# A change to a kernel

A Trainium2 kernel in raw Bass. Each change is traced through the code before it is run; then its result is given, and at the end why.

## The inputs

From the reference program:

~~~python
D_MODEL = 1024
BATCH = 1
SEQ = 256
DEPTH = 2
CHUNK = 64
N_MIXERS = 2
POOL_WINDOWS = (2, 4, 8, 16)
POOL_GROUPS = len(POOL_WINDOWS)
POOL_GW = D_MODEL // POOL_GROUPS
N_HEADS = 16
HEAD_DIM = D_MODEL // N_HEADS
LEFT_CHUNKS = 8
BAND_CHUNKS = LEFT_CHUNKS + 1
BAND = BAND_CHUNKS * CHUNK
REL_CLIP = 256
D_FF = 2816
CONV_W = 3
N_A = (DEPTH + 1) // 2
N_B = DEPTH // 2
EPS = 1e-6
DEPTH_2 = 1
RET_HEADS = 8
RET_DK = 64
RET_DV = 128
RET_CHUNK = 128
ROPE_BASE = 10000.0
SB_HEADS = 8
SB_DH = 64
SB_BLOCK = 128
PEER_HEADS = 8
N_KEYS = 128
N_EXPERTS = N_KEYS * N_KEYS
PEER_TOPK = 16
PEER_DKEY = 256
PEER_CHUNK = 128
RET_QK = RET_HEADS * RET_DK
RET_V = RET_HEADS * RET_DV
SB_W = SB_HEADS * SB_DH
IN_SIZES = (RET_QK, RET_QK, RET_V, RET_V, SB_W, SB_W, SB_W, D_MODEL, D_MODEL)
IN_WIDTH = sum(IN_SIZES)
_drawn_inputs = setup_inputs
def setup_inputs(seed=0):
    out = dict(first_inputs(seed))
    for name, value in second_inputs(seed + 1).items():
        if name != "x":
            out[name + "_2"] = value
    return out
def setup_inputs(seed=0):
    import zlib
    import numpy as np
    out = dict(_drawn_inputs(seed))
    spreads = {}
    factors = {'attn_q_norm': 8.0,
     'attn_k_norm': 8.0,
     'attn_rel_bias': 3.495,
     'ffn_conv_b': 3.16,
     'norm_attn_2': 3.824,
     'ret_q_norm_2': 7.126,
     'ret_k_norm_2': 7.228,
     'ret_group_norm_2': 20.917,
     'sb_q_norm_2': 32.76,
     'sb_k_norm_2': 30.467,
     'norm_ffn_2': 28.128}
    for name, (base, spread) in spreads.items():
        noise = np.random.default_rng([zlib.crc32(name.encode()), seed]).standard_normal(out[name].shape)
        drawn = base * np.exp(spread * noise) if base else spread * noise
        out[name] = __import__('jax').numpy.asarray(drawn.astype(out[name].dtype))
    for name, factor in factors.items():
        out[name] = (out[name] * factor).astype(out[name].dtype)
    return out
~~~

## The kernel

This version passes the check below. Parts that the changes do not touch are left out, as marked.

~~~python
import math
from contextlib import ExitStack
import numpy as np
import concourse.bass as bass
from concourse import mybir
F = mybir.dt.float32
R = mybir.dt.float32r
U32 = mybir.dt.uint32
B16 = mybir.dt.bfloat16
ALU = mybir.AluOpType
ACT = mybir.ActivationFunctionType
AX = mybir.AxisListType.X
T = 256
D = 1024
KD = D // 128
# ... lines 16 to 22 left out
_PARAMS = [("mix_norm0", 8), ("mix_norm1", 8), ("ffn_norm0", 8), ("ffn_norm1", 8), ("pool_b", 8),
           ("pool_scale", 8), ("attn_q_norm", 1), ("attn_k_norm", 1), ("conv0", 66), ("conv1", 66),
# ... lines 25 to 39 left out
def _order():
    names = [("pool", 0), ("pool", 1)]
    def ffn(l):
        names.extend([(f"gate{l}", 0), (f"val{l}", 0), (f"gate{l}", 1)])
        for j in range(1, JF):
            names.append((f"val{l}", j))
            if j < JF - 1:
                names.append((f"gate{l}", j + 1))
            if j < JF - 2:
# ... lines 49 to 55 stand in the diff
    names.extend(("sqk", k) for k in range(8))
    names.extend(("sv", k) for k in range(4))
    names.extend(("rqk", k) for k in range(8))
    for name in ("rv", "rg", "ga", "gb"):
        names.extend((name, k) for k in range(8))
    names.extend(("sbbr", k) for k in range(4))
# ... lines 62 to 65 left out
            names.append(("wout", m - 1))
    names.extend([("rbr", 7), ("wout", 5), ("wout", 6), ("wout", 7)])
    names.extend(("pq", k) for k in range(16))
    names.extend(("u", k) for k in range(128))
    names.extend(("w", k) for k in range(128))
    return names
ORDER = _order()
N_BLOCKS = len(ORDER)
AT = {name: b for b, name in enumerate(ORDER)}
ENTRY = [0, AT["gate0", 0], AT["qk", 0], AT["gate1", 0], AT["sqk", 0], AT["pq", 0]]
GAIN = ["mix_norm0", "ffn_norm0", "mix_norm1", "ffn_norm1", "norm_attn_2", "norm_ffn_2"]
SECOND = [b + 1 for b in ENTRY[1:]]
ATT, MIX, PQ, UP, WP = AT["qk", 0], AT["sqk", 0], AT["pq", 0], AT["u", 0], AT["w", 0]
NQUAD = T // 4
ROUTED = 42
QUAD = [ROUTED + 13 * i // 10 for i in range(NQUAD)]
QUAD_AT = {c: i for i, c in enumerate(QUAD)}
def low_on_pool(b):
    return PQ + 5 <= b < UP + ROUTED + 2
LOW = []
_made = [0, 0]
# ... lines 87 to 94 stand in the diff
    _made[high_on_pool(_b)] += 1
# ... lines 96 to 110 stand in the diff
RBR_SLOT = {57: 0, 58: 1, 60: 2, 62: 3, 64: 4, 66: 5, 68: 6, 69: 7}
EXP_SLOT = {21: 0, 38: 1}
def tokens_before(c):
    return 4 * meets_before(c)
def tmg_of(c):
# ... lines 116 to 118 left out
def c128(i):
    return slice(128 * i, 128 * i + 128)
def head_rows(a):
    return slice(64 * a, 64 * a + 64)
SPANS = ((0, 128), (128, 384))
TURN_SLOT = {27: 0, 42: 1}
def build(nc, wall, par, con, xt, rel, keys, out):
    ctx = ExitStack()
    with ctx:
        def sb(name, shape, dt=F, where=None):
            return (where or ctx).enter_context(nc.sbuf_tensor(name, shape, dt))
        def sem(name):
            return ctx.enter_context(nc.semaphore(name))
# ... lines 132 to 135 left out
        PAR, COM = sb("PAR", [128, NPAR]), sb("COM", [128, NCOMMON])
        NHALF, ONEC = sb("NHALF", [128, 2, 8]), sb("ONEC", [128, 1])
        RN = sb("RN", [128, T])
        SM = [sb(f"SM{i}", [128, 2]) for i in range(3)]
        bank = [ctx.enter_context(nc.psum_tensor(f"ps{i}", [128, 512], F)) for i in range(8)]
        IDENT, ONE = COM[:, 0:128], COM[:, 128:129]
# ... lines 142 to 152 left out
        NR = [sb(f"NR{i}", [128, 8, 2, 8], F, early) for i in range(3)]
# ... lines 154 to 160 left out
        with ExitStack() as ph:
            B = sb("B", [128, 16, 384], F, ph)
            Q, K = sb("Q", [128, KD, T], F, ph), sb("K", [128, KD, T], F, ph)
            VN = sb("VN", [128, 2, D], F, ph)
            SS, PT = sb("SS", [128, 16, 384], F, ph), sb("PT", [128, 16, 384], F, ph)
            MX, NM, SE, RC = (sb(n, [128, 32], F, ph) for n in ("MX", "NM", "SE", "RC"))
# ... lines 167 to 172 stand in the diff
            CS, SN = sb("CS", [128, 2, 64], F, ph), sb("SN", [128, 2, 64], F, ph)
            CG, SG = (sb(n, [128, 2, 2, 64], F, ph) for n in ("CG", "SG"))
            SEL1 = sb("SEL1", [8, 512], F, ph)
            DEC = sb("DEC", [128, 8, 384], F, ph)
            RQ, RK, SQ, SK = (sb(n, [128, 4, T], F, ph) for n in ("RQ", "RK", "SQ", "SK"))
# ... lines 178 to 223 left out
        assert top // T > ROUTED
        d_x = [sem(f"d_x{i}") for i in range(4)]
        d_raw = [sem(f"d_raw{i}") for i in range(NRAW)]
        d_rel = [sem(f"d_rel{i}") for i in range(4)]
        d_dec = [sem(f"d_dec{i}") for i in range(4)]
        d_par, d_con, d_win, d_mid, d_iota, d_key, d_out = (sem(n) for n in (
            "d_par", "d_con", "d_win", "d_mid", "d_iota", "d_key", "d_out"))
        s_blk, s_hi, s_hip, s_lo, s_lop = (sem(n) for n in ("s_blk", "s_hi", "s_hip", "s_lo", "s_lop"))
        s_x, s_hh, s_hl, s_sq, s_sum, s_n1, s_ms, s_pw, s_iv, s_bc, s_rn, s_acc = (sem(n) for n in (
            "s_x", "s_hh", "s_hl", "s_sq", "s_sum", "s_n1", "s_ms", "s_pw", "s_iv", "s_bc", "s_rn", "s_acc"))
        s_const, s_bs, s_xb, s_pn, s_pm = (sem(n) for n in ("s_const", "s_bs", "s_xb", "s_pn", "s_pm"))
        s_v0, s_a1, s_v1, s_cv, s_silu, s_srn, s_v3, s_gh, s_gl = (sem(n) for n in (
            "s_v0", "s_a1", "s_v1", "s_cv", "s_silu", "s_srn", "s_v3", "s_gh", "s_gl"))
        s_ev, s_evn, s_hsum, s_hms, s_hpow, s_hinv, s_htr, s_hrt, s_hsel, s_hfin = (sem(n) for n in (
# ... lines 238 to 245 stand in the diff
            "s_tab", "s_rc", "s_rs", "s_rr", "s_u1", "s_ud", "s_u2", "s_uy", "s_u3", "s_uc", "s_uq", "s_ug", "s_rth", "s_rtl"))
        s_rgs, s_gas, s_gbs, s_sbm, s_rp = (sem(n) for n in ("s_rgs", "s_gas", "s_gbs", "s_sbm", "s_rp"))
        s_xin, s_xn, s_qt, s_pqk, s_scm, s_sc, s_route, s_gt, s_rtr = (sem(n) for n in (
            "s_xin", "s_xn", "s_qt", "s_pqk", "s_scm", "s_sc", "s_route", "s_gt", "s_rtr"))
        s_oh, s_pd, s_pp, s_bt, s_mm, s_mc, s_gel, s_tmg, s_xo = (sem(n) for n in (
# ... lines 251 to 254 left out
        def low(eng, b):
# ... lines 256 to 258 left out
            ins = eng.tensor_tensor(wl, RAW[:, b % NRAW, :], wh.bitcast(F), ALU.subtract)
            ins.then_inc(s_lop if LOW[b][0] else s_lo, 1)
        def sync_program(sp):
            sp.dma_start(PAR[:, :], par).then_inc(d_par, 16)
            for k in range(4):
                two = slice(2 * k, 2 * k + 2)
                sp.dma_start(XT[:, two, :], xt[:, two, :]).then_inc(d_x[k], 16)
            sp.dma_start(COM[:, :], con[:, 0:NCOMMON]).then_inc(d_con, 16)
            for b in range(N_BLOCKS):
# ... lines 268 to 272 left out
                if b == ATT + 5:
                    sp.wait_ge(s_x, 16)
                if ATT + 7 <= b < ATT + 23 and (b - ATT - 7) % 4 == 0:
                    g = (b - ATT - 7) // 4
                    sp.dma_start(B[:, 4 * g:4 * g + 4, :], rel[:, 4 * g:4 * g + 4, :]).then_inc(d_rel[g], 16)
                if b == MIX + 5:
# ... lines 279 to 298 left out
        def pool_program(pool):
# ... lines 300 to 302 left out
            def group_power(g):
                pool.wait_ge(s_nms, g + 1)
                pool.tensor_tensor(NR[0][:, g], NR[1][:, g], NHALF[:, :, :], ALU.pow).then_inc(s_npw, 1)
# ... lines 306 to 308 left out
            def high(b):
                pool.wait_ge(d_raw[b % NRAW], 16 * (b // NRAW + 1))
                pool.wait_ge(s_blk, b - NSPLIT + 1)
                pool.tensor_copy(WH[:, b % NSPLIT, :], RAW[:, b % NRAW, :]).then_inc(s_hip, 1)
            def second(r):
                high(ENTRY[r] + 1)
# ... lines 315 to 323 left out
            def ffn(l):
                for j in range(JF):
                    q = JF * l + j
                    pool.wait_ge(s_silu, q + 1)
                    pool.tensor_tensor(FS[:, j % 2, :], FS[:, j % 2, :], RN[:, :], ALU.mult).then_inc(s_srn, 1)
# ... lines 329 to 339 stand in the diff
            second(4)
            for n in range(3, 70):
                high(MIX + n + 2)
                if n == 5:
                    power(4)
                if n in (5, 8, 20):
                    group_power({5: 4, 8: 5, 20: 7}[n])
                for m in range(4):
# ... lines 348 to 351 left out
                    elif u == 5:
# ... lines 353 to 356 left out
            for b in range(PQ + 3, WP):
                low_if_mine(b + 2)
                if high_on_pool(b + 2):
                    high(b + 2)
        def scalar_program(act):
            def high(b):
                act.wait_ge(d_raw[b % NRAW], 16 * (b // NRAW + 1))
                if b >= NSPLIT:
                    act.wait_ge(s_blk, b - NSPLIT + 1)
                act.activation(WH[:, b % NSPLIT, :], RAW[:, b % NRAW, :], ACT.Copy).then_inc(s_hi, 1)
            def enter(r):
                b0 = ENTRY[r]
# ... lines 369 to 372 left out
                for m in range(KD):
# ... lines 374 to 379 left out
                    act.activation(HH[:, m, :], XT[:, m, :], ACT.Identity, scale=par_col(GAIN[r], m)).then_inc(s_hh, 1)
# ... lines 381 to 407 left out
            for k in range(4):
                act.wait_ge(s_blk, k // 2 + 1)
                act.activation(ZN[:, k % 2, 512 * (k // 2):512 * (k // 2) + 512], bank[k][:, :], ACT.Copy,
                               scale=SM[0][:, k % 2:k % 2 + 1]).then_inc(s_pn, 1)
            enter(1)
            def ffn(l):
                def conv_now(j):
                    act.wait_ge(s_v0, JF * l + j + 1)
                    act.activation(FC[:, j % 2, :], FG[:, j % 2, :], ACT.Identity, bias=par_col(f"conv_b{l}", j),
                                   scale=par_col(f"conv{l}", 44 + j)).then_inc(s_a1, 1)
# ... lines 418 to 420 left out
                def product_high(j):
                    if j >= 3:
                        act.wait_ge(s_blk, AT[f"out{l}", j - 3] + 1)
                    act.wait_ge(s_v3, JF * l + j + 1)
                    act.activation(FH[:, j % 3, :], FP[:, j % 2, :], ACT.Copy).then_inc(s_gh, 1)
                conv_now(0)
                high(ENTRY[1 + 2 * l] + 5)
# ... lines 428 to 430 left out
                for j in range(1, JF - 1):
                    if j > 1:
                        high(AT[f"val{l}", j] + 2)
                    high(AT[f"gate{l}", j + 1] + 2)
                    silu(j)
                    high(AT[f"gate{l}", j + 1] + 3)
# ... lines 437 to 439 left out
                high(AT[f"out{l}", JF - 1])
                product_high(JF - 1)
                high(AT[f"out{l}", JF - 1] + 1)
            def natural(dst, c, two, b):
                act.wait_ge(s_blk, b + 1)
                for t_ in range(2):
                    act.activation(dst[:, t_, 512 * c:512 * c + 512], bank[two[t_]][:, :], ACT.Identity,
                                   scale=SM[0][:, t_:t_ + 1]).then_inc(s_evn, 1)
            ffn(0)
            enter(2)
            def group_squares(g, squares):
                act.wait_ge(s_blk, (ATT if g < 4 else MIX) + NAT_LAST[g] + 1)
                if g >= 2:
                    act.wait_ge(s_nred, g - 1)
                for t_ in range(2):
# ... lines 455 to 463 stand in the diff
                    o, src = dst[:, 2 * i:2 * i + 2, :].rearrange("p k t -> p (k t)"), bank[NTR_BANK[g][i]][:, :]
                    if gain is None:
                        act.activation(o, src, ACT.Copy).then_inc(s_nev, 1)
                    else:
                        act.activation(o, src, ACT.Copy, scale=par_col(gain)).then_inc(s_nev, 1)
            def exps(m):
                act.wait_ge(s_neg, m + 1)
                for i, (lo, hi) in enumerate(SPANS):
                    for a in range(2):
                        c, h = 4 * m + 2 * i + a, 2 * m + a
                        act.activation(SS[:, h, lo:hi], SS[:, h, lo:hi], ACT.Exp, bias=NM[:, c:c + 1],
                                       accum_out=SE[:, c:c + 1]).then_inc(s_exp, 1)
            def weights_copied(m):
# ... lines 477 to 511 stand in the diff
            ffn(1)
            enter(4)
            def stick_copied(m):
                if m >= 2:
                    act.wait_ge(s_zv, m - 1)
                for a in range(2):
                    act.wait_ge(s_z, 2 * m + a + 1)
                    act.activation(ZS[:, m % 2, 384 * a:384 * a + 384], bank[Z_BANK[m][a]][:, 0:384], ACT.Copy,
                                   scale=0.125).then_inc(s_zc, 1)
# ... lines 521 to 523 left out
            def stick_softplus(two):
                for m in two:
                    act.wait_ge(s_zb, m + 1)
                    act.activation(LS[:, m % 2, :], LS[:, m % 2, :], ACT.Exp, scale=-1.0).then_inc(s_zx, 1)
                for m in two:
# ... lines 529 to 533 left out
            def stick_high(m):
                act.wait_ge(s_zv, m + 1)
                act.activation(SBH[:, m, :], bank[Z_BANK[m][0]][:, 0:T], ACT.Copy).then_inc(s_sbh, 1)
            def retention_copied(m):
# ... lines 538 to 540 left out
                act.activation(LS[:, m % 2, 0:512], bank[2][:, :], ACT.Copy).then_inc(s_uy, 1)
            def retention_centred(m):
                act.wait_ge(s_u3, m + 1)
                act.activation(LS[:, m % 2, 0:512], bank[3][:, :], ACT.Copy).then_inc(s_uc, 1)
            def retention_high(m):
                for a in range(2):
                    h = 2 * m + a
                    act.wait_ge(s_ug, h + 1)
                    act.activation(RTH[:, h, :], LS[:, m % 2, T * a:T * a + T], ACT.Copy).then_inc(s_rth, 1)
            for n in range(3, 71):
# ... lines 551 to 596 left out
                if n in RBR_SLOT:
                    m = RBR_SLOT[n]
                    if m >= 3:
                        act.wait_ge(s_blk, AT["wout", m - 3] + 1)
                    act.wait_ge(s_rp, m + 1)
                    act.activation(MH[:, m % 3, :], RP[:, m % 2, :], ACT.Copy).then_inc(s_gh, 1)
            enter(5)
            def scores_copied(q4):
                for t_ in range(2):
                    act.wait_ge(s_scm, 2 * q4 + t_ + 1)
                    act.activation(SC[t_][:, 4 * q4:4 * q4 + 4, :],
                                   bank[7 - t_][:, :].rearrange("p (a b) -> p a b", b=128), ACT.Copy).then_inc(s_sc, 1)
# ... lines 609 to 611 left out
            def gelu(c):
                n = tokens_before(c)
                act.wait_ge(s_blk, UP + c + 1)
# ... lines 615 to 623 left out
            def met(i, n):
                act.wait_ge(s_mm, i + 1)
                src = bank[7 - i % 2][:, :].rearrange("p (t c) -> p c t", t=4)
                act.activation(BIG3[:, n:128, 4 * i:4 * i + 4], src[:, n:128, :], ACT.Copy).then_inc(s_mc, 1)
            def weighted(i):
# ... lines 629 to 631 left out
                for t in range(4):
                    j = 4 * i + t
                    ins = act.activation(ONEH[:, i % 2, 3, t // 2, :, t % 2], OH2[:, i % 2, t // 2, :, t % 2], ACT.Copy,
                                         scale=RB3[:, j:j + 1])
# ... lines 636 to 640 left out
            for m in range(KD):
                if m < KD - 1:
                    act.wait_ge(s_pqk, m + 1)
                else:
                    act.wait_ge(s_blk, PQ + 16)
                act.wait_ge(s_xn, m + 1)
                act.activation(HH[:, m, :], XT[:, m, :], ACT.Copy).then_inc(s_hh, 1)
# ... lines 648 to 661 left out
            def activations_high(c):
                if c >= 2:
                    act.wait_ge(s_blk, WP + c - 1)
                act.activation(GH[:, c % 2, :], BIG3[:, c, :], ACT.Copy).then_inc(s_gh, 1)
# ... lines 666 to 671 left out
        def tensor_program(pe):
            def mm(o, l, r, start, stop):
                return pe.matmul(o, l, r, start=start, stop=stop, skip_group_check=True)
# ... lines 675 to 690 left out
            def block(b, o, hi=HH, lo=HL, per_k=None, half=None, done_k=None):
                wait_low(pe, b)
                project(b, o, hi, lo, KD, 0, per_k, half, done_k).then_inc(s_blk, 1)
            def accumulate(b, hi, lo, first=False, free=None, at=0):
# ... lines 695 to 700 left out
                ins.then_inc(s_blk, 1)
            def accumulate_last(b, ops, made, first=0):
                wait_low(pe, b)
                pe.wait_ge(*made[0])
                for i, m0, n in ((0, 0, 4), (1, 0, 2), (0, 4, 2), (1, 2, 2), (0, 6, 2), (1, 4, 2), (1, 6, 2)):
                    s = (b + i) % NSPLIT
                    if i and m0 == 0:
                        wait_low(pe, b + 1)
                        pe.wait_ge(*made[1])
                    for m in range(m0, m0 + n):
                        ins = mm3(acc(m, first), WH[:, s, c128(m)], WL[:, s, c128(m)], *ops[i], False, i == 1)
                    if m == 7:
                        ins.then_inc(s_blk, 1)
                    elif i:
                        ins.then_inc(s_acc, 1)
            def natural(b, kb, two, per_k=None):
# ... lines 717 to 725 left out
                ins.then_inc(s_blk, 1)
            def norm_sum(r, o):
                pe.wait_ge(s_sum, 4 * r + 4)
                mm(o[:, 0:1], SQN[:, 0, c128(0)], ONE, True, True)
                mm(o[:, 1:2], SQN[:, 0, c128(1)], ONE, True, True).then_inc(s_n1, 1)
            def norm_spread(r, o):
                pe.wait_ge(s_iv, 4 * r + 4)
                mm(o[:, c128(0)], SM[0][:, 0:1].to_broadcast([128, 128]), IDENT, True, True)
                mm(o[:, c128(1)], SM[0][:, 1:2].to_broadcast([128, 128]), IDENT, True, True).then_inc(s_bc, 1)
# ... lines 735 to 744 left out
            for half in range(2):
# ... lines 746 to 755 left out
                ins.then_inc(s_blk, 1)
            pe.wait_ge(d_win, 16)
            for m in range(KD):
# ... lines 759 to 761 left out
                mm(o[:, 0:T], ZN[:, 0, c128(m)], WIN[:, g, 0:T], True, False)
                mm(o[:, 128:T], ZN[:, 1, c128(m)], WIN[:, g, T:384], False, True).then_inc(s_pm, 1)
            enter(1)
            def ffn(l):
                base = JF * l
                def out_block(j):
                    pe.wait_ge(s_gl, base + j + 1)
                    accumulate(AT[f"out{l}", j], FH[:, j % 3, :], FL[:, j % 3, :], j == 0)
                for j in range(1, JF):
                    if j >= 2:
                        pe.wait_ge(s_v3, base + j - 1)
                    block(AT[f"val{l}", j], bank[5 + 2 * (j % 2)][:, 0:T])
                    if j < JF - 1:
                        pe.wait_ge(s_v0, base + j)
                        block(AT[f"gate{l}", j + 1], bank[4 + 2 * ((j + 1) % 2)][:, 0:T])
# ... lines 777 to 779 left out
                accumulate_last(AT[f"out{l}", JF - 2], [(FH[:, j % 3, :], FL[:, j % 3, :]) for j in (JF - 2, JF - 1)],
                                [(s_gl, base + j + 1) for j in (JF - 2, JF - 1)])
            ffn(0)
            def group_turned(g, nat):
                if g >= 6:
                    pe.wait_ge(s_rr, 4 * (g - 6) + 4)
                    pe.wait_ge(s_nsq, 2 * g + 2)
# ... lines 787 to 796 stand in the diff
                    for j in range(4):
                        ins = pe.transpose(bank[NTR_BANK[g][i]][:, c128(j)], nat[:, g % 2, j % 2, c128(2 * i + j // 2)], IDENT)
                    ins.then_inc(s_nt, 1)
            def scores(m):
                pe.wait_ge(s_nev, 4 if m < 4 else 8)
                if m:
                    pe.wait_ge(s_bia, 4 * m)
                for a in range(2):
                    o, r = bank[SCO_BANK[a]], head_rows(a)
# ... lines 806 to 832 stand in the diff
                b = ATT + n
# ... lines 834 to 863 stand in the diff
                pe.wait_ge(s_nev, 12)
                if m >= 2:
                    pe.wait_ge(s_sbl, m - 1)
                for a in range(2):
                    o, r = bank[Z_BANK[m][a]], head_rows(a)
                    mm(o[:, 0:T], SK[r, m, 0:128], SQ[r, m, :], True, True)
                    mm(o[:, T:384], SK[r, m, 128:T], SQ[r, m, 128:T], True, True).then_inc(s_z, 1)
            def stick_later(m):
                pe.wait_ge(d_mid, 112)
                pe.wait_ge(s_zm, m + 1)
                for a in range(2):
                    o, n2 = bank[Z_BANK[m][a]], NS[:, m % 2, 384 * a:384 * a + 384]
                    mm(o[:, 0:T], TRI[:, :], n2[:, 0:T], True, False)
                    mm(o[:, 128:T], ONES[:, :], n2[:, T:384], False, False)
                    mm(o[:, T:384], TRI[:, :], n2[:, T:384], False, True).then_inc(s_zt, 1)
            def stick_values(m):
# ... lines 880 to 882 left out
                for a in range(2):
                    h, r, l2 = 2 * m + a, head_rows(a), LS[:, m % 2, 384 * a:384 * a + 384]
                    mm(o[r, 0:T], SV[:, 0, 64 * h:64 * h + 64], l2[:, 0:T], True, False)
                    ins = mm(o[r, 128:T], SV[:, 1, 64 * h:64 * h + 64], l2[:, T:384], False, True)
                ins.then_inc(s_zv, 1)
            def retention_scores(m):
                pe.wait_ge(s_nev, 16)
# ... lines 890 to 893 left out
                for a in range(2):
                    o, r = bank[a], head_rows(a)
                    mm(o[:, 0:T], RK[r, m, 0:128], RQ[r, m, :], True, True)
                    mm(o[:, T:384], RK[r, m, 128:T], RQ[r, m, 128:T], True, True).then_inc(s_u1, 1)
# ... lines 898 to 907 left out
            def retention_centre(m):
# ... lines 909 to 911 left out
                mm(bank[3][:, :], CEN[:, :], LS[:, m % 2, 0:512], True, True).then_inc(s_u3, 1)
# ... lines 913 to 932 left out
            for n in range(71):
# ... lines 934 to 936 left out
                elif n < 12:
                    if n == 8:
                        pe.wait_ge(s_nsc, 6)
                        pe.wait_ge(s_nsq, 10)
                    natural(b, n - 8, (4, 5))
                elif n < 20:
                    if n == 12:
                        pe.wait_ge(s_nsc, 8)
# ... lines 945 to 947 left out
                elif n < 28:
                    if n % 4 == 0:
                        pe.wait_ge(s_nev, 14 if n == 20 else 16)
# ... lines 951 to 958 left out
                elif n < 56:
# ... lines 960 to 962 left out
                    for g in range(2):
                        i = 24 + 2 * (n - 52) + g
                        pe.wait_ge(s_ev, i - 2)
                        project(b, bank[4 + i % 3][:, 0:T], SBH, SBL, 4, 512 * g).then_inc(s_blk if g else s_sbm, 1)
# ... lines 967 to 1059 left out
            for c in range(128):
# ... lines 1061 to 1069 left out
                ins.then_inc(s_blk, 1)
        def vector_program(dve):
            def tt(o, a, b, op):
                return dve.tensor_tensor(o, a, b, op)
            def stt(o, a, s, b, op0, op1):
                return dve.scalar_tensor_tensor(out=o, in0=a, scalar=s, in1=b, op0=op0, op1=op1)
# ... lines 1076 to 1101 left out
            def enter(r):
                b0 = ENTRY[r]
                def x_low(m):
                    dve.wait_ge(s_hh, 8 * r + m + 1)
                    stt(HL[:, m, :], XT[:, m, :], par_col(GAIN[r], m), HH[:, m, :].bitcast(F), ALU.mult,
                        ALU.subtract).then_inc(s_hl, 1)
                for m in range(KD):
                    if r >= 2:
                        if m == 6:
                            dve.wait_ge(s_blk, b0)
# ... lines 1112 to 1150 left out
            def ffn(l):
                base = JF * l
                def gate(j):
                    dve.wait_ge(s_blk, AT[f"gate{l}", j] + 1)
# ... lines 1155 to 1163 left out
                def product(j):
                    dve.wait_ge(s_srn, base + j + 1)
                    dve.wait_ge(s_blk, AT[f"val{l}", j] + 1)
                    tt(FP[:, j % 2, :], FS[:, j % 2, :], bank[5 + 2 * (j % 2)][:, 0:T], ALU.mult).then_inc(s_v3, 1)
                def product_low(j):
                    s = j % 2
                    dve.wait_ge(s_gh, base + j + 1)
                    tt(FL[:, j % 3, :], FP[:, s, :], FH[:, j % 3, :].bitcast(F), ALU.subtract).then_inc(s_gl, 1)
# ... lines 1172 to 1195 left out
            def take(n, o, src):
                dve.wait_ge(s_blk, n + 1)
                tt(o, src[:, 0:T], RN[:, :], ALU.mult).then_inc(s_ev, 1)
            def group_mean(g, squares):
                dve.wait_ge(s_nsq, 2 * g + 2)
                rt, ms, y = (x[:, g] for x in NR)
                dve.tensor_reduce(y, squares[:, g % 2].rearrange("p t (h d) -> p t h d", d=64), AX, ALU.add).then_inc(s_nred, 1)
                dve.wait_ge(s_nred, g + 1)
                dve.wait_ge(s_em, 1 + g // 4)
                stt(ms, y, 1.0 / 64, EM[:, :].unsqueeze(2).to_broadcast([128, 2, 8]), ALU.mult, ALU.add).then_inc(s_nms, 1)
# ... lines 1206 to 1208 left out
            def group_root(g, factor=1.0):
                rt, ms, y = (x[:, g] for x in NR)
                k = g - (g > 6)
                dve.wait_ge(s_npw, k + 1)
                tt(y, rt, rt, ALU.mult).then_inc(s_niv, 1)
                dve.wait_ge(s_niv, 4 * k + 1)
                tt(y, y, ms, ALU.mult).then_inc(s_niv, 1)
                dve.wait_ge(s_niv, 4 * k + 2)
                dve.tensor_scalar(y, y, -0.5 * factor, 1.5 * factor, ALU.mult, ALU.add).then_inc(s_niv, 1)
                dve.wait_ge(s_niv, 4 * k + 3)
                tt(rt, rt, y, ALU.mult).then_inc(s_niv, 1)
                dve.wait_ge(s_niv, 4 * k + 4)
            def heads(ap):
                return ap.rearrange("p (h d) -> p h d", d=64)
            def group_scaled(g, nat, src):
                for t_ in range(2):
                    tt(heads(nat[:, g % 2, t_, :]), heads(src[t_]), NR[0][:, g, t_, :].unsqueeze(2).to_broadcast([128, 8, 64]),
                       ALU.mult).then_inc(s_nsc, 1)
            def biased(m):
                dve.wait_ge(s_mb, 2 * (m // 2) + 2)
                for a in range(2):
# ... lines 1230 to 1236 stand in the diff
                for i, (lo, hi) in enumerate(SPANS):
                    c = 4 * m + 2 * i
                    dve.tensor_reduce(MX[:, c:c + 2], SS[:, 2 * m:2 * m + 2, lo:hi], AX, ALU.max).then_inc(s_max, 1)
                dve.wait_ge(s_max, 2 * m + 2)
                dve.tensor_scalar(NM[:, 4 * m:4 * m + 4], MX[:, 4 * m:4 * m + 4], -1.0, None, ALU.mult).then_inc(s_neg, 1)
# ... lines 1242 to 1253 stand in the diff
                if n - 2 in SCO_SLOT:
                    reciprocals(SCO_SLOT[n - 2])
# ... lines 1256 to 1280 stand in the diff
            enter(4)
            def stick_terms(m):
                Z, L, N = ZS[:, m % 2, :], LS[:, m % 2, :], NS[:, m % 2, :]
                dve.wait_ge(s_zl, m + 1)
                if m >= 2:
                    dve.wait_ge(s_zv, m - 1)
                stt(N, Z, 0.0, L, ALU.max, ALU.add).then_inc(s_zn, 1)
                dve.wait_ge(s_zn, m + 1)
                n2 = N.rearrange("p (a c) -> p a c", a=2)
                tt(n2, n2, NMASK[:, :].unsqueeze(1).to_broadcast([128, 2, 384]), ALU.mult).then_inc(s_zm, 1)
                stt(Z, Z, 0.0, L, ALU.min, ALU.subtract).then_inc(s_zs, 1)
# ... lines 1292 to 1297 left out
            def stick_weights(m):
                l2 = LS[:, m % 2, :].rearrange("p (a c) -> p a c", a=2)
                dve.wait_ge(s_ze, m + 1)
                stt(l2, l2, -1.0, NMASK[:, :].unsqueeze(1).to_broadcast([128, 2, 384]), ALU.mult,
                    ALU.mult).then_inc(s_zw, 1)
            def stick_low(m):
                dve.wait_ge(s_sbh, m + 1)
                tt(SBL[:, m, :], bank[Z_BANK[m][0]][:, 0:T], SBH[:, m, :].bitcast(F), ALU.subtract).then_inc(s_sbl, 1)
            def tables():
                dve.wait_ge(d_mid, 112)
                for i, name in enumerate(("ret_q_norm", "ret_k_norm")):
                    c = PCOL[name]
                    gain = PAR[:, c:c + 64].unsqueeze(1).to_broadcast([128, 2, 64])
                    tt(CG[:, i], CS[:, :, :], gain, ALU.mult).then_inc(s_tab, 1)
                    tt(SG[:, i], SN[:, :, :], gain, ALU.mult).then_inc(s_tab, 1)
            def rotated(g, t_):
                i, src = g - 6, heads(bank[NAT_BANK[g][t_]][:, :])
                c, s, o = heads(MROT[:, 0, t_, :]), heads(MROT[:, 1, t_, :]), heads(MNAT[:, g % 2, t_, :])
                if t_ == 0:
                    dve.wait_ge(s_tab, 4)
                    dve.wait_ge(s_blk, MIX + NAT_LAST[g] + 1)
                    dve.wait_ge(s_nt, 2 * g - 2)
                    if i:
                        dve.wait_ge(s_rr, 4)
                tt(c, src, CG[:, i, t_, :].unsqueeze(1).to_broadcast([128, 8, 64]), ALU.mult).then_inc(s_rc, 1)
                tt(s, src, SG[:, i, t_, :].unsqueeze(1).to_broadcast([128, 8, 64]), ALU.mult).then_inc(s_rs, 1)
# ... lines 1324 to 1327 left out
            def value_mean(m):
                dve.wait_ge(s_hsum, m + 1)
                sums = bank[7][:, 0:4].rearrange("p (k c) -> p k c", k=2)
                stt(MS[m % 2][1][:, :, :], sums, 1.0 / 128, EQ[:, :, 2 * m:2 * m + 2], ALU.mult, ALU.add).then_inc(s_hms, 1)
# ... lines 1332 to 1341 left out
            def value_normed(m):
                dve.wait_ge(s_hsel, m + 1)
                for a in range(2):
                    o = LS[:, m % 2, T * a:T * a + T]
                    stt(o, o, par_col("group_norm", 2 * m + a), bank[3][:, T * a:T * a + T], ALU.mult, ALU.mult).then_inc(s_hfin, 1)
            def retention_decayed(m):
                dve.wait_ge(d_dec[m], 16)
                for a in range(2):
                    h = 2 * m + a
                    dve.wait_ge(s_u1, h + 1)
                    for t_, lo, hi in ((0, 0, T), (1, T, 384)):
                        stt(ZS[:, m % 2, 384 * a + lo:384 * a + hi], bank[a][:, lo:hi], NR[0][:, 7, t_, h:h + 1],
                            DEC[:, h, lo:hi], ALU.mult, ALU.mult).then_inc(s_ud, 1)
            def retention_gated(m):
# ... lines 1356 to 1360 left out
                for a in range(2):
                    h, y = 2 * m + a, LS[:, m % 2, T * a:T * a + T]
                    dve.wait_ge(s_rth, h + 1)
                    tt(RTL[:, h, :], y, RTH[:, h, :].bitcast(F), ALU.subtract).then_inc(s_rtl, 1)
            for n in range(3, 71):
# ... lines 1366 to 1377 left out
                for c in (n - 1,):
# ... lines 1379 to 1382 left out
                    elif 52 <= c < 56:
                        dve.wait_ge(s_gbs, 2)
                        for g in range(2):
                            m = 2 * (c - 52) + g
                            if g:
                                dve.wait_ge(s_blk, b + 1)
# ... lines 1389 to 1391 left out
                    elif n in RBR_SLOT:
                        m = RBR_SLOT[n]
                        r = RP[:, m % 2, :]
                        dve.wait_ge(s_blk, b + 1)
# ... lines 1396 to 1399 left out
                if n in RBR_SLOT:
                    m = RBR_SLOT[n]
                    dve.wait_ge(s_gh, 2 * JF + m + 1)
                    tt(ML[:, m % 3, :], RP[:, m % 2, :], MH[:, m % 3, :].bitcast(F), ALU.subtract).then_inc(s_gl, 1)
# ... lines 1404 to 1412 left out
                if n == 18:
                    dve.wait_ge(s_nms, 7)
                    dve.tensor_scalar(EQ[:, :, :], NR[1][:, 6], EPS, None, ALU.mult).then_inc(s_em, 1)
# ... lines 1416 to 1468 left out
            def soft_start(t_):
                dve.wait_ge(s_route, nr)
                tt(GT, CV, CV[:, :, 0:1].to_broadcast([128, 8, 16]), ALU.subtract).then_inc(s_gt, 1)
# ... lines 1472 to 1489 left out
            def soft_end(t_):
# ... lines 1491 to 1495 left out
                tt(GT, GT, SMX.unsqueeze(2).to_broadcast([128, 8, 16]), ALU.mult).then_inc(s_gt, 1)
# ... lines 1497 to 1538 left out
            for m in range(KD):
                stt(XT[:, m, :], XT[:, m, :], par_col("norm_ffn_2", m), RN[:, :], ALU.mult, ALU.mult).then_inc(s_xn, 1)
            dve.wait_ge(d_iota, 16)
            done(dve.tensor_copy(IREP[:, :, :], IOTA.unsqueeze(2).to_broadcast([128, 128, 2])))
            for l in range(3, 16):
                for k in (0, 1, 2) if l == 3 else (l - 1,):
                    dve.wait_ge(s_blk, PQ + k + 1)
# ... lines 1546 to 1634 left out
def _params(i):
    def two(v):
# ... lines 1637 to 1707 left out
~~~

## The check

Each version is built for the chip and then run in the instruction-level simulator with its race detector on. The run must end, and the outputs must be finite and agree with the reference within bounds. A version can fail by a data race, a semaphore race, a deadlock, NaN or inf, wrong values, a read of memory that it has not written, or a refusal by the build. The simulator fills memory that was never written with NaN and refuses most reads of bytes that still belong to an earlier tile. The race detector takes semaphore waits and drains, with what follows from them, as order. Queue order serves between TensorE's matmuls and transposes, except in the row-tile case below; on another engine it does not order a compute instruction's write after an earlier compute instruction's read, whatever the distance. It also counts as data races, when nothing orders them, two engines on one PSUM bank and 32-partition quadrant, reads included; two matmuls from different row tiles of one tiling mode into one bank and quadrant; and two Pool instructions in which different Q7 cores both read or both write the same 16 partitions, the cores being counted from each operand's start partition. A wait on an engine's compute instruction covers its earlier compute instructions. Most reads of SBUF or PSUM bytes last written under another tensor's name are refused, padding included.

## Change 1, to the kernel above

~~~diff
--- before.py
+++ after.py
@@ -49,7 +49,7 @@
                 names.append((f"out{l}", j - 1))
         names.extend((f"out{l}", j) for j in (JF - 3, JF - 2, JF - 1))
     ffn(0)
-    for g in (0, 2, 1, 3):
+    for g in (2, 0, 3, 1):
         names.extend(("qk", 4 * g + k) for k in range(4))
     names.extend([("v", k) for k in range(8)] + [("wo", k) for k in range(8)])
     ffn(1)
@@ -87,8 +87,9 @@
 for _b in range(N_BLOCKS):
     _made[low_on_pool(_b)] += 1
     LOW.append((low_on_pool(_b), _made[low_on_pool(_b)]))
+HIGH_ATT = (13, 15, 17, 19, 21, 23, 24, 26)
 def high_on_pool(b):
-    return b in SECOND or ATT + 5 <= b < ENTRY[3] or MIX + 5 <= b < ENTRY[5] or UP + ROUTED + 4 <= b < WP
+    return b in SECOND or b - ATT in HIGH_ATT or MIX + 5 <= b < ENTRY[5] or UP + ROUTED + 4 <= b < WP
 HIGH = []
 _made = [0, 0]
 for _b in range(N_BLOCKS):
@@ -96,15 +97,16 @@
     HIGH.append((high_on_pool(_b), _made[high_on_pool(_b)]))
 NAT_BANK = [(4, 5), (6, 7), (4, 5), (6, 7), (4, 5), (6, 7), (6, 7), (4, 5)]
 NAT_LAST = [3, 7, 11, 15, 3, 7, 15, 19]
-NTR_BANK = [(0, 1), (2, 3), (4, 5), (6, 7), (0, 1), (2, 3), (6, 7), (4, 5)]
-SCALED = {1: 0, 3: 1, 4: 2, 5: 3}
+NTR_BANK = [(0, 1), (2, 3), (0, 1), (6, 7), (0, 1), (2, 3), (6, 7), (4, 5)]
+SCALED = {0: 0, 2: 1, 4: 2, 5: 3}
 SPREAD = {1: 0, 3: 1, 4: 2, 5: 3}
 SCO_BANK = (2, 3)
 PTR_BANK = (0, 1)
 PV_BANK = [4, 5, 2, 3]
 Z_BANK = [(0, 1), (2, 3)] * 2
-SCO_SLOT = {12: 0, 13: 1, 15: 2, 16: 3, 19: 4, 20: 5, 22: 6, 23: 7}
-PV_SLOT = {20: (0, 1), 21: (2, 3), 24: (4, 5), 26: (6,), 27: (7,)}
+SCO_SLOT = {10: 0, 12: 1, 14: 2, 16: 3, 18: 4, 20: 5, 21: 6, 23: 7}
+PV_SLOT = {20: 0, 21: 1, 24: 2, 26: 3}
+VT_SLOT = {21: 0, 22: 1, 25: 2, 27: 3}
 STICK_SLOT = {12: (0, 1), 21: (2, 3)}
 RETENTION = 31
 GATED_SLOT = {42: 0, 43: 1, 48: 2, 53: 3}
@@ -167,6 +169,7 @@
             with ExitStack() as sub:
                 ANAT, ASQ = (sb(n, [128, 2, 2, 512], F, sub) for n in ("ANAT", "ASQ"))
             AH, AL = sb("AH", [128, KD, T], R, ph), sb("AL", [128, KD, T], R, ph)
+            AN = sb("AN", [128, 2, 512], F, ph)
         with ExitStack() as ph:
             NMASK = sb("NMASK", [128, 384], F, ph)
             TRI, ONES, CEN = (sb(n, [128, 128], F, ph) for n in ("TRI", "ONES", "CEN"))
@@ -238,8 +241,9 @@
             "s_ev", "s_evn", "s_hsum", "s_hms", "s_hpow", "s_hinv", "s_htr", "s_hrt", "s_hsel", "s_hfin"))
         s_em, s_nsq, s_nq, s_nred, s_nms, s_npw, s_niv, s_nsc, s_nt, s_nev = (sem(n) for n in (
             "s_em", "s_nsq", "s_nq", "s_nred", "s_nms", "s_npw", "s_niv", "s_nsc", "s_nt", "s_nev"))
-        s_mb, s_sco, s_bia, s_max, s_neg, s_exp, s_rec, s_prob, s_ptr, s_pt, s_pv, s_ah, s_al = (sem(n) for n in (
-            "s_mb", "s_sco", "s_bia", "s_max", "s_neg", "s_exp", "s_rec", "s_prob", "s_ptr", "s_pt", "s_pv", "s_ah", "s_al"))
+        s_mb, s_sco, s_bia, s_max, s_neg, s_exp, s_rec, s_ptr, s_pt, s_pv, s_an, s_at, s_ah, s_al = (sem(n) for n in (
+            "s_mb", "s_sco", "s_bia", "s_max", "s_neg", "s_exp", "s_rec", "s_ptr", "s_pt", "s_pv", "s_an", "s_at", "s_ah",
+            "s_al"))
         s_z, s_zc, s_zb, s_zx, s_zl, s_zn, s_zm, s_zs, s_zt, s_za, s_ze, s_zw, s_zv, s_sbh, s_sbl = (sem(n) for n in (
             "s_z", "s_zc", "s_zb", "s_zx", "s_zl", "s_zn", "s_zm", "s_zs", "s_zt", "s_za", "s_ze", "s_zw", "s_zv", "s_sbh", "s_sbl"))
         s_tab, s_rc, s_rs, s_rr, s_u1, s_ud, s_u2, s_uy, s_u3, s_uc, s_uq, s_ug, s_rth, s_rtl = (sem(n) for n in (
@@ -329,11 +333,12 @@
             ffn(0)
             second(2)
             for n in range(3, 30):
-                high(ATT + n + 2)
-                if n == 5:
+                if n in (5, 9, 13, 17):
+                    group_power(n // 4 - 1)
+                if n == 10:
                     power(2)
-                if n in (5, 8, 13, 16):
-                    group_power({5: 0, 8: 1, 13: 2, 16: 3}[n])
+                if high_on_pool(ATT + n + 2):
+                    high(ATT + n + 2)
             second(3)
             power(3)
             ffn(1)
@@ -455,9 +460,9 @@
                     act.activation(squares[:, g % 2, t_, :], bank[NAT_BANK[g][t_]][:, :], ACT.Square).then_inc(s_nsq, 1)
             def group_copied(g):
                 for t_ in range(2):
-                    if g:
-                        act.wait_ge(s_nt, 2)
-                    act.activation(ANAT[:, 0, t_, :], bank[NAT_BANK[g][t_]][:, :], ACT.Copy).then_inc(s_nq, 1)
+                    if g == 3:
+                        act.wait_ge(s_nt, 4)
+                    act.activation(ANAT[:, 1, t_, :], bank[NAT_BANK[g][t_]][:, :], ACT.Copy).then_inc(s_nq, 1)
             def group_taken(g, dst, gain):
                 for i in range(2):
                     act.wait_ge(s_nt, 2 * g + i + 1)
@@ -477,35 +482,29 @@
                 for a in range(2):
                     act.wait_ge(s_ptr, 2 * m + a + 1)
                     act.activation(PT[:, 2 * m + a, :], bank[PTR_BANK[a]][:, 0:384], ACT.Copy).then_inc(s_pt, 1)
-            def weights(m):
-                act.wait_ge(s_rec, m + 1)
-                for i, (lo, hi) in enumerate(SPANS):
-                    for a in range(2):
-                        c, h = 4 * m + 2 * i + a, 2 * m + a
-                        act.activation(SS[:, h, lo:hi], SS[:, h, lo:hi], ACT.Copy, scale=RC[:, c:c + 1]).then_inc(s_prob, 1)
-            def values_high(m):
-                act.wait_ge(s_pv, 2 * (m // 2) + 2)
-                act.activation(AH[:, m, :], bank[PV_BANK[m // 2]][:, T * (m % 2):T * (m % 2) + T], ACT.Copy).then_inc(s_ah, 1)
+            def values_high(g):
+                act.wait_ge(s_at, g + 1)
+                act.activation(AH[:, 2 * g:2 * g + 2, :].rearrange("p k t -> p (k t)"), bank[PV_BANK[g]][:, :],
+                               ACT.Copy).then_inc(s_ah, 1)
             for n in range(3, 31):
-                if n in (4, 8, 12, 16):
-                    group_squares(n // 4 - 1, ASQ)
-                if n in (7, 12, 14, 19):
-                    g = {7: 0, 12: 1, 14: 2, 19: 3}[n]
-                    group_taken(g, (Q, K)[g % 2][:, 4 * (g // 2):4 * (g // 2) + 4, :], ("attn_q_norm", "attn_k_norm")[g % 2])
+                if n in (9, 10, 16, 18):
+                    g = {9: 0, 10: 1, 16: 2, 18: 3}[n]
+                    group_taken(g, (K, Q)[g % 2][:, 4 * (g // 2):4 * (g // 2) + 4, :], ("attn_k_norm", "attn_q_norm")[g % 2])
                 if n == 20:
                     natural(VN, 0, (4, 5), ATT + 19)
                 if n == 24:
                     natural(VN, 1, (6, 7), ATT + 23)
-                if n - 4 in SCO_SLOT:
-                    weights_copied(SCO_SLOT[n - 4])
+                if n - 3 in SCO_SLOT:
+                    weights_copied(SCO_SLOT[n - 3])
+                if n in (8, 16):
+                    act.wait_ge(s_blk, ATT + NAT_LAST[n // 4 - 1] + 1)
+                    group_copied(n // 4 - 1)
+                if n in (4, 8, 12, 16):
+                    group_squares(n // 4 - 1, ASQ)
                 if not high_on_pool(ATT + n + 2):
                     high(ATT + n + 2)
-                if n in (4, 12):
-                    group_copied(n // 4 - 1)
-                for m in PV_SLOT.get(n - 1, ()):
-                    values_high(m)
-                if n - 2 in SCO_SLOT:
-                    weights(SCO_SLOT[n - 2])
+                if n - 1 in VT_SLOT:
+                    values_high(VT_SLOT[n - 1])
                 if n - 1 in SCO_SLOT:
                     exps(SCO_SLOT[n - 1])
             enter(3)
@@ -787,10 +786,12 @@
                 elif g in SCALED:
                     pe.wait_ge(s_nsc, 2 * SCALED[g] + 2)
                 else:
-                    pe.wait_ge(s_nq, g + 2)
+                    pe.wait_ge(s_nq, g + 1)
                     pe.wait_ge(s_nsq, 2 * g + 2)
                 if g == 0:
                     pe.wait_ge(s_ms, 3)
+                elif g == 2:
+                    pe.wait_ge(s_pt, 4)
                 elif g == 4:
                     pe.wait_ge(s_rn, 3)
                 for i in range(2):
@@ -806,27 +807,36 @@
                     mm(o[:, 0:128], Q[r, m, 0:128], K[r, m, 0:128], True, True)
                     mm(o[:, 128:384], Q[r, m, 128:256], K[r, m, :], True, True).then_inc(s_sco, 1)
             def turn(m):
-                pe.wait_ge(s_prob, 4 * m + 4)
-                if m:
+                pe.wait_ge(s_exp, 4 * m + 4)
+                if m == 2:
+                    pe.wait_ge(s_nev, 6)
+                elif m:
                     pe.wait_ge(s_pt, 2 * m)
                 for a in range(2):
                     for i in range(3):
                         ins = pe.transpose(bank[PTR_BANK[a]][:, c128(i)], SS[:, 2 * m + a, c128(i)], IDENT)
                     ins.then_inc(s_ptr, 1)
             def values(m):
-                o, c = bank[PV_BANK[m // 2]], T * (m % 2)
+                o = bank[PV_BANK[m // 2]]
                 pe.wait_ge(s_pt, 2 * m + 2)
                 pe.wait_ge(s_evn, 2 if m < 4 else 4)
                 if m >= 4:
                     pe.wait_ge(s_bia, 32)
                 for a in range(2):
-                    h, r = 2 * m + a, head_rows(a)
-                    mm(o[r, c:c + T], VN[:, 0, 64 * h:64 * h + 64], PT[:, h, 0:T], True, False)
-                    ins = mm(o[r, c + 128:c + T], VN[:, 1, 64 * h:64 * h + 64], PT[:, h, T:384], False, True)
+                    h, c = 2 * m + a, T * (m % 2) + 64 * a
+                    v0, v1 = (VN[:, t_, 64 * h:64 * h + 64] for t_ in range(2))
+                    mm(o[:, c:c + 64], PT[:, h, 0:128], v0, True, True)
+                    mm(o[:, c + 128:c + 192], PT[:, h, 128:T], v0, True, False)
+                    ins = mm(o[:, c + 128:c + 192], PT[:, h, T:384], v1, False, True)
                 ins.then_inc(s_pv, 1)
+            def values_turned(g):
+                pe.wait_ge(s_an, g + 1)
+                for i in range(4):
+                    ins = pe.transpose(bank[PV_BANK[g]][:, c128(i)], AN[:, g % 2, c128(i)], IDENT)
+                ins.then_inc(s_at, 1)
             def free_for_wo(k):
                 if k < 2:
-                    pe.wait_ge(s_al, 2 * k + 2)
+                    pe.wait_ge(s_al, k + 1)
                 else:
                     pe.wait_ge(s_evn, 4)
             for n in range(31):
@@ -834,30 +844,36 @@
                 if n < 16:
                     if n == 8:
                         pe.wait_ge(s_nsq, 2)
+                        pe.wait_ge(s_nsc, 2)
+                    elif n == 12:
+                        pe.wait_ge(s_nsq, 4)
                         pe.wait_ge(s_nq, 2)
-                    elif n == 12:
-                        pe.wait_ge(s_nsc, 2)
                     natural(b, n % 4, NAT_BANK[n // 4], 16 if n < 4 else None)
                 elif n < 24:
-                    if n % 4 == 0:
-                        pe.wait_ge(s_nev, 6 if n == 16 else 8)
+                    if n == 16:
+                        pe.wait_ge(s_nsc, 4)
+                    elif n == 20:
+                        pe.wait_ge(s_nev, 8)
                     natural(b, n % 4, (4, 5) if n < 20 else (6, 7))
                 elif n < 30:
                     m = n - 24
-                    pe.wait_ge(s_al, m + 1)
+                    pe.wait_ge(s_al, m // 2 + 1)
                     accumulate(b, AH[:, m, :], AL[:, m, :], m == 0, free_for_wo if m == 0 else None, 4)
                 else:
-                    accumulate_last(b, [(AH[:, m, :], AL[:, m, :]) for m in (6, 7)], [(s_al, 7), (s_al, 8)], 4)
+                    accumulate_last(b, [(AH[:, m, :], AL[:, m, :]) for m in (6, 7)], [(s_al, 4), (s_al, 4)], 4)
                 if n == 4:
                     norm_sum(2, bank[0])
-                if n in (6, 11, 13, 18):
-                    group_turned({6: 0, 11: 1, 13: 2, 18: 3}[n], ANAT)
-                if n - 3 in SCO_SLOT:
-                    turn(SCO_SLOT[n - 3])
+                if n in (8, 9, 15, 17):
+                    group_turned({8: 0, 9: 1, 15: 2, 17: 3}[n], ANAT)
                 if n in SCO_SLOT:
                     scores(SCO_SLOT[n])
-                for m in PV_SLOT.get(n, ()):
-                    values(m)
+                if n - 2 in SCO_SLOT:
+                    turn(SCO_SLOT[n - 2])
+                if n in VT_SLOT:
+                    values_turned(VT_SLOT[n])
+                if n in PV_SLOT:
+                    values(2 * PV_SLOT[n])
+                    values(2 * PV_SLOT[n] + 1)
             enter(3)
             ffn(1)
             def stick_scores(m):
@@ -1230,7 +1246,7 @@
                     h, o = 2 * m + a, bank[SCO_BANK[a]]
                     dve.wait_ge(s_sco, h + 1)
                     for t_, (lo, hi) in enumerate(SPANS):
-                        stt(SS[:, h, lo:hi], o[:, lo:hi], NR[0][:, 2 * (h // 8), t_, h % 8:h % 8 + 1], B[:, h, lo:hi], ALU.mult,
+                        stt(SS[:, h, lo:hi], o[:, lo:hi], NR[0][:, 2 * (h // 8) + 1, t_, h % 8:h % 8 + 1], B[:, h, lo:hi], ALU.mult,
                             ALU.add).then_inc(s_bia, 1)
             def maxima(m):
                 dve.wait_ge(s_bia, 4 * m + 4)
@@ -1242,12 +1258,22 @@
             def reciprocals(m):
                 dve.wait_ge(s_exp, 4 * m + 4)
                 dve.reciprocal(RC[:, 4 * m:4 * m + 4], SE[:, 4 * m:4 * m + 4]).then_inc(s_rec, 1)
-            def values_low(m):
-                dve.wait_ge(s_ah, 2 * (m // 2) + 2)
-                tt(AL[:, m, :], bank[PV_BANK[m // 2]][:, T * (m % 2):T * (m % 2) + T], AH[:, m, :].bitcast(F), ALU.subtract).then_inc(s_al, 1)
+            def values_normed(g):
+                dve.wait_ge(s_pv, 2 * g + 2)
+                dve.wait_ge(s_rec, 2 * g + 2)
+                if g >= 2:
+                    dve.wait_ge(s_at, g - 1)
+                tt(heads(AN[:, g % 2, :]), heads(bank[PV_BANK[g]][:, :]), RC[:, 8 * g:8 * g + 8].unsqueeze(2).to_broadcast(
+                    [128, 8, 64]), ALU.mult).then_inc(s_an, 1)
+            def values_low(g):
+                dve.wait_ge(s_ah, g + 1)
+                two = [x[:, 2 * g:2 * g + 2, :].rearrange("p k t -> p (k t)") for x in (AL, AH)]
+                tt(two[0], bank[PV_BANK[g]][:, :], two[1].bitcast(F), ALU.subtract).then_inc(s_al, 1)
             def natural_banks(g):
                 return [bank[i][:, :] for i in NAT_BANK[g]]
             for n in range(3, 31):
+                if n in VT_SLOT:
+                    values_normed(VT_SLOT[n])
                 if n - 1 in SCO_SLOT:
                     biased(SCO_SLOT[n - 1])
                     maxima(SCO_SLOT[n - 1])
@@ -1256,25 +1282,25 @@
                 if n == 5:
                     norm_mean(2, bank[0])
                     eps_of_x(2)
-                if n in (5, 8, 13, 16):
-                    group_mean({5: 0, 8: 1, 13: 2, 16: 3}[n], ASQ)
-                for m in PV_SLOT.get(n - 1, ()):
-                    values_low(m)
+                if n in (5, 9, 13, 17):
+                    group_mean(n // 4 - 1, ASQ)
+                if n - 1 in VT_SLOT:
+                    values_low(VT_SLOT[n - 1])
                 low_if_mine(ATT + n + 2)
-                if n == 6:
+                if n == 11:
                     norm_root(2)
-                if n in (7, 15):
-                    group_root((n - 7) // 4, 0.125)
-                if n in (6, 9, 18, 20):
-                    g = {6: 0, 9: 1, 18: 2, 20: 3}[n]
+                if n in (10, 18):
+                    group_root((n - 6) // 4, 0.125)
+                if n in (10, 14, 18, 20):
+                    g = {10: 0, 14: 1, 18: 2, 20: 3}[n]
                     dve.wait_ge(d_rel[g], 16)
                     dve.memset(B[0:64, 4 * g:4 * g + 4, 64:128], -1e30).then_inc(s_mb, 1)
                     dve.memset(B[0:64, 4 * g:4 * g + 4, 320:384], -1e30).then_inc(s_mb, 1)
-                if n in (10, 17):
-                    g = 1 if n == 10 else 3
+                if n in (7, 14):
+                    g = 0 if n == 7 else 2
                     group_root(g)
-                    if g == 3:
-                        dve.wait_ge(s_nt, 4)
+                    if g == 2:
+                        dve.wait_ge(s_nt, 2)
                     group_scaled(g, ANAT, natural_banks(g))
             enter(3)
             ffn(1)
~~~

### Trace

1. Hunks in order.
- ORDER: qk groups load as 2, 0, 3, 1, so position 0 is K heads 0-7, 1 is Q heads 0-7, 2 is K high, 3 is Q high, if block group 0 was Q before.
- HIGH_ATT: in the attention phase Pool makes high halves only at ATT+13,15,17,19,21,23,24,26, plus SECOND.
- NTR_BANK[2] becomes (0,1); SCALED {0:0,2:1,4:2,5:3}; SCO_SLOT, PV_SLOT, VT_SLOT are new.
- New AN [128,2,512] in the attention phase; s_prob goes, s_an and s_at come.
- Pool loop: group_power at 5,9,13,17, power(2) at 10.
- Scalar: group_copied writes ANAT slot 1; values_high per pair; loop reordered.
- Tensor: group_turned, turn, values and values_turned, free_for_wo, waits.
- Vector: NR index in biased, values_normed, values_low, loop order.

2. Which groups are scaled? Scaled K is g=0,2 (position 0, 2), copied Q is g=1,3. group_taken uses (K,Q)[g%2], so K takes g=0,2 with attn_k_norm. The Q rsqrt is per query row and goes into biased through NR[0][:, 2*(h//8)+1]: g=1 and 3. group_root(g,0.125) at n=10 gives (10-6)//4=1 and at n=18 gives 3. At n=7, 14 group_root(0), group_root(2). Consistent. s_niv counting uses k=g: roots run in order 0 (n=7), 1 (10), 2 (14), 3 (18); waits 4k+1.. match. Pool powers are 5,9,13,17 -> g 0,1,2,3, means the same slots. Consistent.

3. ANAT slots. group_scaled(g) writes g%2=0 for g=0,2; group_copied writes slot 1 for g=1,3. group_turned reads nat[:, g%2]. Reuse: scaled g=2 waits s_nt>=2, which is group 0 turned (2 per group). Copied g=3 waits s_nt>=4, groups 0 and 1 turned. Turned order is 8:0, 9:1, 15:2, 17:3. Good. s_nq: g=1 makes 2, g=3 makes 4; wait g+1 = 2, 4. Good. s_nsc: 2 for g=0, 4 for g=2; SCALED waits 2, 4. Later groups 4 and 5 wait 6 and 8, the same.

4. Natural banks. n=8 writes (4,5), last read by squares g=0 (s_nsq 2) and scaled g=0 (s_nsc 2). n=12 writes (6,7), read by squares g=1 (4) and copy g=1 (s_nq 2). n=16 values write (4,5), read by squares g=2 and scaled g=2. It waits s_nsc 4 only. Are squares g=2 covered? Group_scaled(2) follows group_root(2), s_npw 3, Pool power, s_nms 3, group_mean(2) waits s_nsq 6. Covered through the chain. n=20 writes (6,7): group 3 natural in (6,7), and NTR_BANK[3]=(6,7). s_nev 8 means taken g=3 done, which follows s_nt 8, which follows s_nq 4 and s_nsq 8. Good.

5. Scalar and Vector on one bank at once? Group 0: squares (ACT, n=4) then scaled (DVE) through the mean chain. Group 1: ACT at n=8 does group_copied then squares, both ACT. Group 1's DVE never reads its bank. s_nsq before the mean. Fine.

6. Banks 0 and 1. n=4 norm_sum(2) uses bank 0; norm_mean reads it, s_ms 3. The power moves to 10 and norm_root(2) to 11. group_turned(0) at n=8 waits s_ms 3: norm_mean read bank 0. Where is the norm for r=2 used? The V scale uses SM[0] in natural(VN) at n=20, after norm_root at n=11. No wait on s_iv is printed in natural for either version, so is order present? ACT natural(VN,0) at n=20 waits s_blk ATT+20; PE block n=16 waited s_nsc 4, incremented by DVE at its n=14, after norm_root(2) at n=11. A wait on a compute instruction covers its engine's earlier compute instructions, so SM[0] is ordered. The earlier enter(2) bank 0 usage is unchanged.

7. Norm_root(2) versus SM writers: Pool power(2) at its n=10 waits s_ms 3, DVE at n=5. Pool order 9: group_power(1) waits s_nms 2, from DVE n=9; then power(2), needed by DVE n=11. DVE n=10 root(1) needs s_npw 2 from Pool n=9. No cycle.

8. High halves order. Pool at n issues high(ATT+n+2) for n+2 in HIGH_ATT: n=11,13,15,17,19,21,22,24. SECOND includes ENTRY+1, from second(). ACT gives the rest: n=3 onward, ATT+5... . At ACT n up to 30, high(ATT+32)= b beyond ENTRY[3]? ENTRY[3]=ATT+32 (16+8+8). ATT+33 is in SECOND and left to second(3). Formerly Pool loop n=3..29 made ATT+5..ATT+31; the ACT at n=30 makes ATT+32. Now ACT makes ATT+5..12,14,16,18,20,22,25,27..32. Pool ends at ATT+26 in a loop to n=29. All covered. wait counts come from HIGH, recomputed.

9. ACT stall test. ACT n=8: group_copied(1) waits s_blk ATT+8 (block n=7). PE n=7 needs high ATT+7, made by ACT n=5. Then squares(1) and high(ATT+10), which waits s_blk b-NSPLIT+1. NSPLIT is left out. ACT n=9: group_taken(0) waits s_nt 1: PE n=8 block then turned(0). PE n=8 block needs high(ATT+8), ACT n=6; s_nsc 2 from DVE n=7 root(0). DVE n=7 needs Pool power 0 (n=5), from DVE mean n=5. Fine. ACT n=10: taken(1) waits s_nt 4, PE after block 9, high from ACT n=7, s_nq 2, s_nsq 4 done n=8. Fine. Next high ATT+11 at ACT n=9 precedes. PE n=10 block uses high from ACT n=8, scores(0) needs s_nev 4. Fine.

10. ACT n=11: exps(0) after high(ATT+13)? That is Pool's. exps waits s_neg 1, DVE n=11 biased(0), maxima(0). biased(0) waits s_mb 2 (DVE n=10, before) and s_sco from PE n=10. NR[0] g=1 root at n=10. Good; the final root multiply is waited inside group_root. PE n=12: scores(1) waits s_bia 4, then turn(0) waits s_exp 4, ACT n=11. ACT n=13: weights_copied(0). Then PE n=14: scores(2), turn(1) waits s_pt 2. DVE n=12: reciprocals(0) at SCO_SLOT[n-2]. Fine.

11. PTR bank reuse. PE n=15 turned(2) writes banks 0 and 1, waits s_pt 4: weights_copied(1), ACT n=15 (12+3). ACT n=15 waits s_ptr 4, PE n=14 turn(1), earlier. turn(1) needs exps(1), ACT n=13. Good. turn(2) at PE n=16 waits s_nev 6: taken(2), ACT n=16, which needs s_nt 6 from PE 15. PE n=16 comes with scores(3) first. ACT n=16 starts with taken(2): fine. m=2 does not wait s_pt, but s_pt 4 was already awaited in turned(2). PE turned(3) at n=17 banks 6,7: after s_nq 4, s_nsq 8 at ACT n=16; block 15 done. ACT n=16 weights_copied(n-3=13) none.

12. Scores for m≥4 wait s_nev 8: m=4 at n=18, taken(3) at ACT n=18, first. ACT n=18 prior: n=17 weights_copied(2) (14+3) needs turn(2), PE 16. exps(3) at ACT n=17 needs DVE n=17 biased(3). biased(4) at DVE n=19 reads NR g=3, root at 18, B masks s_mb 2*(4//2)+2=6, from the third memset pair, DVE n=18. Biased(2), n=15: s_mb 4, n=14; d_rel[1]. Heads 4-7 sit in B slice 1. Good. m=6 at n=22: s_mb 8 at n=20. Good. d_rel DMA g at b=ATT+7,11,15,19 precedes; its wait for raw slots is left out.

13. EM use in group_mean waits s_em 1, eps_of_x at n=5 just before group_mean(0). Good.14. Values. PV at PE n=20, 21, 24, 26; turned at 21, 22, 25, 27. Column 256(m%2)+128t+64a matches RC column 4m+2t+a, and each transposed 128 columns land as AH[:, m, t]. Bank 4: values(0,1) wait s_evn 2; AN waits s_pv 2; the turn waits s_an 1; ACT waits s_at 1; DVE waits s_ah 1. AN reuse waits s_at g-1. The bank-2 values wait s_bia 32. AH and AL follow the freed ANAT and ASQ, and AN lies past them. This part closes, provided block numbers are what the loops suppose.

15. Are they? Every step above took ATT as the first attention block. The lines are `ATT, MIX, ... = AT["qk", 0], ...` and `ENTRY = [0, AT["gate0", 0], AT["qk", 0], ...]`. Call S the index after the last out0 block. The old order (0,2,1,3) put ("qk",0) at S. The new order (2,0,3,1) puts ("qk",8..11) at S..S+3 and ("qk",0) at S+4. So ATT = ENTRY[2] = S+4, while ENTRY[3] = S+32 = ATT+28. Steps 2 to 14 hold only for ATT=S; they are corrected here.

16. Consequences. PE after ffn(0) has made S increments of s_blk (one per block). Its loop uses `b = ATT + n`, starting at S+4, so S..S+3 are never multiplied and every block-number wait is 4 ahead of the real count. Pool `second(2)` does high(S+5), which waits s_blk >= S+6-NSPLIT. ACT in enter(2) and at n=3 works on S+6 and up, with waits b-NSPLIT+1. The count stands at S until PE runs block n=0, so each maker needs four extra blocks of WH room. PE in turn waits on counts from LOW, which include S+1..S+4 that nobody in the printed loops makes (ffn's tail makes only `AT[out]+1` = S). The increments come four short while the WH ring, whose NSPLIT is left out, cannot run ahead. ACT, DVE and PE then all wait.

17. Could a large ring save it? NSPLIT would need more than four spare slots at 4 KiB each in both WH and WL. Even then the loop runs to n=30, block S+34, past ENTRY[3]=S+32, so counts and blocks disagree again and the values would be wrong. The input DMAs also recycle RAW on counts of lows not made.

18. Weighing: the attention arithmetic, banks and semaphores agree, but the anchor `AT["qk", 0]` moved by four blocks. The fault met first is expected at the entry to attention: PE waits for halves never made, makers wait for s_blk. A race or wrong values would come only if the ring were deep. The forecast is a deadlock.

Verdict before the run: it deadlocks (chance of passing: 3 in 100).

### Result

The version deadlocked.

~~~text
DeadlockException: Deadlock detected!
simulate(): machine quiescent with 17 timeline(s) still parked — deadlock:
  core 0 I-1167: parked on SemWait { wait: SyncWait { sync_type: semaphore, id: 105, ant_name: Some("d_raw1"), wait_mode: sem_ge_imm, wait_value: Some(304), wait_reg: None }, receive_overhead_ns: 8 }
  core 0 I-18023: parked on SemWait { wait: SyncWait { sync_type: semaphore, id: 125, ant_name: Some("s_hip"), wait_mode: sem_ge_imm, wait_value: Some(2), wait_reg: None }, receive_overhead_ns: 7 }
  core 0 I-202: parked on SemWait { wait: SyncWait { sync_type: semaphore, id: 126, ant_name: Some("s_lo"), wait_mode: sem_ge_imm, wait_value: Some(70), wait_reg: None }, receive_overhead_ns: 0 }
[cut]
~~~

## Trying a fix

Steps 15 and 16 found this. `s_lo` 70 belongs to block 69, one of skipped 68 to 71; `s_hip` 2 belongs to `second(2)`, now block 73, and `d_raw1` 304 likely to its load. Both attention anchors must name the new first block, `("qk", 8)`.

~~~diff
--- before.py
+++ after.py
@@ -73,8 +73,8 @@
 N_BLOCKS = len(ORDER)
 AT = {name: b for b, name in enumerate(ORDER)}
-ENTRY = [0, AT["gate0", 0], AT["qk", 0], AT["gate1", 0], AT["sqk", 0], AT["pq", 0]]
+ENTRY = [0, AT["gate0", 0], AT["qk", 8], AT["gate1", 0], AT["sqk", 0], AT["pq", 0]]
 GAIN = ["mix_norm0", "ffn_norm0", "mix_norm1", "ffn_norm1", "norm_attn_2", "norm_ffn_2"]
 SECOND = [b + 1 for b in ENTRY[1:]]
-ATT, MIX, PQ, UP, WP = AT["qk", 0], AT["sqk", 0], AT["pq", 0], AT["u", 0], AT["w", 0]
+ATT, MIX, PQ, UP, WP = AT["qk", 8], AT["sqk", 0], AT["pq", 0], AT["u", 0], AT["w", 0]
 NQUAD = T // 4
 ROUTED = 42
~~~

`ATT` and `ENTRY[2]` return to block 68, so the 32 attention blocks end at `ENTRY[3]` = 100 and no block is skipped. Pool and Scalar then share the high halves without a gap. The new schedule has not yet run: a bank or buffer reuse, the placement of `AN`, or a left-out use of the old anchor may still fail. The printed waits close, which favours a pass. Chance of passing: 83 in 100.

The patched version passed the check.

The pass confirms that moving both anchors to `("qk", 8)` cures the deadlock; the patched version was not run on a chip. The change stays whole and no order is added. No run tested either anchor line alone. That `d_raw1` 304 is the load of block 73 was a guess, marked likely, since `NRAW` is left out. `ORDER.index` of the first attention block in `_order` would serve as well for both lines.

## Why change 1 failed

The rule comes from the code: every ring block must be prepared in turn, because the waits count blocks. Before the change the order began with g = 0, so `AT["qk", 0]` was the first attention block and both anchors were right by that alone. The missing step is a semaphore wait that nothing meets, which the Trainium skill's page on debugging hangs lists as a cause of hangs, so a chip would hang too (not run).

The trace in hindsight. The forecast of a deadlock was right, and step 15 decided it.

Step 8's "ENTRY[3]=ATT+32 (16+8+8)" is false for the failing version: it is ATT+28, as step 15 corrects.

Step 18's "A race or wrong values would come only if the ring were deep" suggests that a deeper WH ring could let the kernel run on, which is likely wrong: `high` waits on `d_raw` before `s_blk`, and the reload of the raw slot likely waits for the low of block 69, which is never made. No run tested a deeper ring. Step 18's "makers wait for s_blk" is likely false as well for the Pool maker, whose high of block 73 waits on `d_raw` first. Step 17 mentioned RAW recycling only as an addition. The reuse waits and `NSPLIT` are left out, so the ring argument of steps 16 and 17 was partly a guess.

The patched version differs from the failing one only in the anchors, so its pass settles for the simulator that the new attention schedule of steps 2 to 14 holds.

To carry over. When a change reorders a block list, recompute every anchor that names a block by key, such as `AT["qk", 0]`, and check that it still names the first block of its phase and that each ring block has a producer.
